# A change to a kernel

A Trainium2 kernel in raw Bass. Each change is traced through the code before it is run; then its result is given, and at the end why.

## The inputs

From the reference program:

~~~python
D_MODEL = 2048
BATCH = 1
SEQ = 256
DEPTH = 1
CHUNK = 64
PLE_DIM = 256
DN_HEADS = 16
DN_HEAD_DIM = 128
DN_WIDTH = DN_HEADS * DN_HEAD_DIM
SHORT_CONV = 4
CONV_CH = D_MODEL
CONV_KERNEL = 31
N_BRANCHES = 2
EPS = 1e-6
IN_SIZES = (3 * DN_WIDTH,
            DN_WIDTH,
            DN_HEADS,
            DN_HEADS,
            2 * CONV_CH,
            CONV_CH,
            N_BRANCHES * D_MODEL)
IN_COLS = sum(IN_SIZES)
N_HEADS = 16
QK_NOPE_DIM = 128
ROPE_DIM = 64
V_HEAD_DIM = 128
Q_LORA_RANK = 512
KV_LORA_RANK = 512
MLA_WIDTH = N_HEADS * V_HEAD_DIM
CONV_WIDTH = D_MODEL
CONV_K = 3
ROPE_THETA = 10000.0
RMS_EPS = 1e-6
BLOCK_Q = 128
IN_SPLIT = [
    Q_LORA_RANK,
    KV_LORA_RANK,
    ROPE_DIM,
    MLA_WIDTH,
    CONV_WIDTH,
    CONV_WIDTH,
    CONV_WIDTH,
    CONV_WIDTH,
    D_MODEL,
    D_MODEL,
]
IN_TOTAL = sum(IN_SPLIT)
_drawn_inputs = setup_inputs
def setup_inputs(seed=0):
    out = dict(first_inputs(seed))
    for name, value in second_inputs(seed + 1).items():
        if name != "x":
            out[name + "_2"] = value
    return out
def setup_inputs(seed=0):
    import zlib
    import numpy as np
    out = dict(_drawn_inputs(seed))
    spreads = {}
    factors = {'b_gate': 8.0,
     'b_dw': 2.892,
     'ln_b': 6.536,
     'pre_norm_g_2': 2.822,
     'q_a_norm_g_2': 8.0,
     'kv_a_norm_g_2': 8.0,
     'post_norm_g_2': 5.432}
    for name, (base, spread) in spreads.items():
        noise = np.random.default_rng([zlib.crc32(name.encode()), seed]).standard_normal(out[name].shape)
        drawn = base * np.exp(spread * noise) if base else spread * noise
        out[name] = __import__('jax').numpy.asarray(drawn.astype(out[name].dtype))
    for name, factor in factors.items():
        out[name] = (out[name] * factor).astype(out[name].dtype)
    return out
~~~

## The kernel

This version passes the check below. Parts that the changes do not touch are left out, as marked.

~~~python
from contextlib import ExitStack
import concourse.bass as bass
from concourse import mybir
ALU = mybir.AluOpType
ACT = mybir.ActivationFunctionType
AX = mybir.AxisListType
F32 = mybir.dt.float32
F32R = mybir.dt.float32r
I32 = mybir.dt.int32
P = 128
TOK = 256
TT = TOK // P
D = 2048
KT = D // P
NB = 512
NJ = D // NB
CT = NB // P
# ... lines 18 to 27 left out
HEADS, DK = 16, 128
SEQ_CHUNK = 64
GH = 4
TAPS = 31
LEVELS = 5
NCH = TOK // SEQ_CHUNK
SCAN = 2 * (NCH - 1)
CHUNK_ROWS = [slice(c * SEQ_CHUNK, (c + 1) * SEQ_CHUNK) for c in range(TOK // 2 // SEQ_CHUNK)]
SHORT = 4
PLE = 256
C_QKV = 0
C_Z = 3 * D
C_BA = C_Z + D
C_GLU = C_BA + 2 * HEADS
C_ZB = C_GLU + 2 * D
C_GATE = C_ZB + D
# ... lines 44 to 53 left out
C2_CIN = C2_ZM + D
C2_BG = C2_CIN + D
C2_CG = C2_BG + D
C2_ZC = C2_CG + D
C2_GM = C2_ZC + D
C2_GC = C2_GM + D
# ... lines 60 to 65 left out
N_ROWS = R_SC + 3 * SHORT
SQ_X, SQ_LN, SQ_MIX, SQ_PLE, SQ_X2, SQ_OUT = range(1, 7)
RSTD_X, RSTD_LN, RSTD_MIX, RSTD_PLE, RSTD_X2, RSTD_QA, RSTD_KV, RSTD_OUT = range(1, 9)
OP_HT, OP_X1, OP_H2, OP_LAT = 0, NJ, 2 * NJ, 3 * NJ
OP_M, OP_ATTN, OP_Y = 0, NJ, 2 * NJ
ROWS_X = TT
ROWS_PLE = ROWS_X + TT * NJ
TANH_ZB, TANH_Z, TANH_PLE, TANH_ZC, TANH_ZM = 0, NJ, 2 * NJ, 3 * NJ, 4 * NJ
MASK_IDENT, MASK_TRI, MASK_LVL, MASK_CAUSAL = range(1, 5)
# ... lines 75 to 81 stand in the diff
SLOTS = SLOT_SC + 2
AT_ROWS2 = N_ROWS % ROW_SLOT * KT
R2_QA, R2_KV, R2_DN, N_ROWS2 = 0, 4, 8, 9
# ... lines 85 to 92 stand in the diff
        self.kn, self.hn, self.bn = len(halves), sum(n for n, _ in halves), blocks
def plan():
    full = (2, HALF)
    order = [
        ("GLU0", 1, [full] * 4, 1),
        ("BA", 1, [(1, KT * 2 * HEADS)], 0),
# ... lines 99 to 109 left out
        ("KR", 1, [(1, KT * ROPE)], 0),
# ... lines 111 to 119 left out
    for name, iters, chunks, blocks in order:
        phases[name] = Phase(k, len(halves), b, iters, chunks, blocks)
        for _ in range(iters):
# ... lines 123 to 129 left out
class Chain:
    def __init__(self, eng, sem):
        self.eng, self.sem, self.n = eng, sem, 0
    def inc(self, ins):
        ins.then_inc(self.sem, 1)
        self.n += 1
# ... lines 136 to 141 left out
    def step(self):
        self.eng.sem_inc(self.sem, 1)
# ... lines 144 to 150 left out
def build_layer(nc, t, out):
# ... lines 152 to 154 left out
    def sem(name):
        if name not in sems:
            sems[name] = ctx.enter_context(nc.semaphore(name))
        return sems[name]
# ... lines 159 to 176 left out
    with ctx:
# ... lines 178 to 185 left out
        ones_mean = sb("ones_mean", [P, P])
# ... lines 187 to 209 left out
        with ExitStack() as st:
# ... lines 211 to 236 left out
            szT = s1("szT", [P, KT, TOK])
            lnsq = s1("lnsq", [P, CT, TOK])
            lnt = s1("lnt", [P, CT, TOK])
            luh, lul = s1("luh", [P, CT, TOK], F32R), s1("lul", [P, CT, TOK], F32R)
            var = s1("var", [P, TT])
            rows = s1("rows", [P, TOK])
            rdiag = s1("rdiag", [P, TT, P])
        with ExitStack() as st:
            s1 = lambda n, shape, dt=F32: sb(n, shape, dt, st)
            praw = s1("praw", [P, TT, NB])
            cpad = s1("cpad", [P, GH, SHORT - 1 + TOK])
            cy = s1("cy", [P, GH, TOK])
# ... lines 249 to 254 left out
            wq4 = s1("wq4", [P, 3, GH, SHORT])
# ... lines 256 to 315 left out
        X = ctx.enter_context(nc.psum_tensor("aux", [P, 4, NB], F32))
# ... lines 317 to 319 left out
        def used(ph, hl, i=0):
            return HL + ph.h0 + hl + 1 + i * ph.hn
        def freed(ph, bl, i=0):
# ... lines 323 to 325 left out
        def _(sp):
# ... lines 327 to 342 left out
            def rows(src):
                return src.rearrange("r (k c) -> (r k) c", c=P)
            def place(r, n):
                slot, at = divmod(r * KT, P)
                return crow[at:at + n * KT, slot]
            for r, name in ((R_GPRE, "g_pre"), (R_LNG, "ln_g"), (R_LNB, "ln_b")):
                sp.dma_start(place(r, 1), rows(t[name])).then_inc(sem("gains_rows_landed"), 16)
            sp.dma_start(place(R_GPRE2, 1), rows(t["pre_norm_g_2"].rearrange("(a n) -> a n", a=1))).then_inc(sem("gains_rows_landed"), 16)
            sp.dma_start(place(R_CW2, TAPS2), rows(t["conv_w_2"])).then_inc(sem("gains_rows_landed"), 16)
# ... lines 352 to 355 left out
            sp.dma_start(place(R_BDW, 1), rows(t["b_dw"])).then_inc(sem("rows_landed"), 16)
# ... lines 357 to 410 left out
        def _(pool):
# ... lines 412 to 416 left out
            pool.sem_inc(sem("mask_ready"), 1)
            c.link(g.memset(neg_half[:], -0.5))
            def rsqrt(dst, src, scale, ready, value, post=None, half=None, square=None):
                pool.wait_ge(ready, value)
                n = src.shape[-1]
                c.link(g.tensor_scalar(dst, src, scale, EPS, ALU.mult, ALU.add))
                c.link(g.tensor_tensor(dst, dst, neg_half[:, 0:1].to_broadcast([P, n]), ALU.pow))
                if post is not None:
                    c.link(g.tensor_scalar(dst, dst, post, None, ALU.mult))
                if half is not None:
                    c.inc(g.tensor_scalar(half, dst, 0.5, None, ALU.mult))
                    c.link(g.tensor_tensor(square, dst, dst, ALU.mult))
                pool.sem_inc(sem("rstd_ready"), 1)
            rsqrt(stat[:, 2:4], stat[:, 0:2], 1.0 / D, sem("square_ready"), SQ_X)
# ... lines 431 to 435 left out
            for m in (same, tri_incl, strict_lo):
# ... lines 437 to 440 left out
                c.link(g.affine_select(out=v, in_=v, compare_op=ALU.is_ge, fill=0.0, base=SEQ_CHUNK - 1,
                                       pattern=[[SEQ_CHUNK, P // SEQ_CHUNK], [0, SEQ_CHUNK]], channel_multiplier=-1))
# ... lines 443 to 447 left out
            for n in range(2):
                c.link(g.memset(half_ones[n * SEQ_CHUNK:(n + 1) * SEQ_CHUNK, n, :], 1.0))
            c.link(g.memset(ones_mean[:], 1.0 / D))
            pool.sem_inc(sem("mask_ready"), 1)
# ... lines 452 to 464 left out
            for rows_ in CHUNK_ROWS:
# ... lines 466 to 470 left out
            pool.sem_inc(sem("mask_ready"), 1)
            def bias(i):
                pool.dma_start(bgt[:, 0, :], t["b_gate"][0, bass.ds(i * NB, NB)].partition_broadcast(P)).then_inc(sem("bias_landed"), 16)
                pool.dma_start(bgt[:, 1, :], t["b_gate"][0, bass.ds(i * NB + D, NB)].partition_broadcast(P)).then_inc(sem("bias_landed"), 16)
# ... lines 475 to 478 left out
                                   tile[:].rearrange("p t n -> p (t n)")).then_inc(sem("gate_out"), 16)
            bias(0)
            c.restart()
            with pool.Fori(0, PH["GLU"].iters) as i:
                gates_out(i)
# ... lines 484 to 493 stand in the diff
            def inverse_norm(i, dst, src, n, post):
                pool.wait_ge(sem("qk_square"), i * 2 + (n + 1))
                c.step()
                c.link(g.tensor_scalar(dcol[:, dst], dcol[:, src], 0.25, EPS, ALU.mult, ALU.add))
# ... lines 498 to 508 left out
            def columns_k(i, first):
                heads = bass.ds(i * GH, GH)
                inverse_norm(i, 2, 9, 1, 0.5)
                if not first:
                    pool.wait_ge(sem("scan_ready"), i * SCAN)
                    c.step()
                c.link(g.tensor_copy(degl[:], egl[:, :, :, heads]))
                pool.sem_inc(sem("cols_ready"), 1)
            def delta_norm(d):
                pool.wait_ge(sem("o_square"), d + 1)
                c.step()
                c.link(g.tensor_scalar(dcol[:, 10], dcol[:, 11], 1.0 / DK, EPS, ALU.mult, ALU.add))
                c.link(g.tensor_tensor(dcol[:, 10], dcol[:, 10], neg_half[:, 0:1].to_broadcast([P, TT, GH]), ALU.pow))
                pool.sem_inc(sem("o_rstd"), 1)
# ... lines 523 to 528 left out
            def reload(src, dst, ph, i, q):
                pool.wait_ge(w_used, used(ph, ph.hn - 7 + 2 * q, i))
                for n, r in enumerate(dst):
                    pool.dma_start(r[:, CT * q:CT * (q + 1), :].rearrange("p a b -> p (a b)"), src[n, q]).then_inc(sem(f"operand_landed{q}"), 16)
            ln_out(0)
            ln_out(1)
# ... lines 535 to 541 left out
            pool.sem_inc(sem("zeros_ready"), 1)
# ... lines 543 to 586 left out
            for j in range(NJ):
# ... lines 588 to 590 left out
                if j == 1:
                    rsqrt(stat[:, 6:8], stat[:, 4:6], 1.0 / D, sem("square_ready"), SQ_MIX)
            rsqrt(stat[:, 10:12], stat[:, 8:10], 0.25 / D, sem("square_ready"), SQ_PLE, post=0.5)
            pool.wait_ge(sem("op_ready"), OP_H2 - OP_X1 + NJ)
            pool.dma_start(tok(x2_dram), mix[:]).then_inc(sem("x2_out"), 16)
            rsqrt(stat[:, 14:16], stat[:, 12:14], 1.0 / D, sem("square_ready"), SQ_X2, half=stat[:, 40:42], square=stat[:, 42:44])
# ... lines 597 to 600 left out
            pool.sem_inc(sem("mask_ready"), 1)
            rsqrt(stat[:, 48:50], stat[:, 44:46], 1.0 / LORA, acc_free[0], freed(PH["QA"], 0))
            rsqrt(stat[:, 50:52], stat[:, 46:48], 1.0 / LORA, acc_free[1], freed(PH["KVA"], 0))
            pool.sem_inc(sem("ost_free"), 1)
            pool.sem_inc(sem("ct_free"), 1)
            c.restart()
            with pool.Fori(0, NJ) as i:
# ... lines 608 to 611 left out
                pool.sem_inc(sem("ost_free"), 1)
# ... lines 613 to 618 left out
                pool.sem_inc(sem("ct_free"), 1)
# ... lines 620 to 630 left out
            rsqrt(stat[:, 62:64], stat[:, 60:62], 1.0 / D, sem("square_ready"), SQ_OUT)
        @block.scalar
        def _(act):
            c = Chain(act, sem("act_order"))
            A = nc.scalar.activation
            def split(h, i=0, hn=0, kn=0):
# ... lines 637 to 641 left out
                nc.scalar.copy(w_hi[:, h % HL, 0:n], raw[:, k % RAW, x * HALF:x * HALF + n]).then_inc(hi_ready, 1)
            def ahead(ph, hl, i=0):
                split(ph.h0 + hl + LEAD, i, ph.hn, ph.kn)
            def sig(ins, name, value):
                ins.then_inc(sem(name), 1)
                act.wait_ge(sem(name), value)
# ... lines 648 to 650 left out
            def x_scaled(q):
                A(xt[:, 0, q * NB:(q + 1) * NB], xt[:, 0, q * NB:(q + 1) * NB], ACT.Copy, scale=stat[:, 2:3]).then_inc(sem("xn0_ready"), 1)
            def stationary_hi(dst, kt, bank, scale_col, tr_sem, tr_value, hi_sem, hi_value):
                act.wait_ge(tr_sem, tr_value)
                c.inc(A(dst[:, kt], X[:, bank, 0:TOK], ACT.Copy, scale=scale_col[0]))
                sig(A(dst[:, kt + 1], X[:, bank, TOK:2 * TOK], ACT.Copy, scale=scale_col[1]), hi_sem, hi_value)
# ... lines 657 to 668 left out
            def decays_softplus():
# ... lines 670 to 674 left out
                act.sem_inc(sem("table_ready"), 1)
            def decays_exp():
                act.wait_ge(sem("small_done"), SMALL_DECAYS)
# ... lines 678 to 680 left out
                act.sem_inc(sem("table_ready"), 1)
            def decays_kend():
                act.wait_ge(sem("prep_ready"), PREP_KEND)
                c.link(A(kend[:], kend[:], ACT.Exp))
                act.sem_inc(sem("table_ready"), 1)
            def rope_sines():
# ... lines 687 to 689 left out
                act.sem_inc(sem("table_ready"), 1)
# ... lines 691 to 763 left out
            def szT_copy(j):
                act.wait_ge(sem("zT_tr"), j + 1)
                for q in range(2):
                    sig(A(szT[:, j * CT + 2 * q:j * CT + 2 * q + 2], X[:, 2 + q].rearrange("p (a b) -> p a b", a=2), ACT.Copy, scale=0.25),
                        "szT_ready", 2 * j + q + 1)
            def z_steps(hl):
                if at_block(hl, 0) is not None:
                    z_block(at_block(hl, 0))
                if at_block(hl, 3) is not None:
                    szT_copy(at_block(hl, 3))
            for hl in range(ph.hn):
# ... lines 775 to 782 stand in the diff
                for n, (evac, _, pad, (_, conv_end), silu, back) in enumerate(OWN):
                    if hl == back + 1 and n < 2:
                        dst = (qtok, ktok)[n]
                        act.wait_ge(sem("tok_tr"), i * 3 + (n + 1))
                        if not first:
                            act.wait_ge(sem(("qT_tr", "kT_tr")[n]), i * 2)
                        c.inc(nc.scalar.copy(dst[:, 0].rearrange("p h d -> p (h d)"), X[:, 2]))
                        sig(nc.scalar.copy(dst[:, 1].rearrange("p h d -> p (h d)"), X[:, 3]), "tok_ready", i * 2 + (n + 1))
                        sig(A(cy[:].rearrange("p h n -> p (h n)"), dst[:].rearrange("p t h d -> p (t h d)"), ACT.Square),
                            "qk_sq", i * 2 + (n + 1))
                for n, (evac, _, pad, (_, conv_end), silu, back) in enumerate(OWN):
                    if hl == evac:
                        if n or not first:
                            act.wait_ge(sem("ch_tr"), i * 3 + n)
                        act.wait_ge(w_used, used(ph, 8 * n + 7, i))
                        for x in range(TT):
                            nc.scalar.copy(praw[:, x], acc[:, n % 2, x]).then_inc(acc_free[n % 2], 1)
                    if hl == pad:
                        act.wait_ge(sem("ch_tr"), i * 3 + (n + 1))
                        act.wait_ge(sem("conv4_done"), i * 3 + (n + 1))
                        b = OWN_BANKS[n]
                        c.inc(nc.scalar.copy(cpad[:, 0:2, SHORT - 1:], X[:, b].rearrange("p (a b) -> p a b", a=2)))
                        sig(nc.scalar.copy(cpad[:, 2:4, SHORT - 1:], X[:, b + 1].rearrange("p (a b) -> p a b", a=2)),
                            "cpad_ready", i * 3 + (n + 1))
                    if hl == silu:
                        act.wait_ge(sem("conv4_done"), i * 3 + (n + 2))
                        if n or not first:
# ... lines 810 to 815 stand in the diff
                for x in range(TT):
                    for h in range(GH):
                        ins = A(vb[:, x, h], X[:, 2 + x, h * DK:(h + 1) * DK], ACT.Copy, scale=dcol[:, 6, x, h:h + 1])
                        if (x, h) != (TT - 1, GH - 1):
                            c.inc(ins)
# ... lines 821 to 823 left out
            def bank_copies(dst, banks, tr, dv, name, per=2, at=0):
                for x in range(TT):
                    act.wait_ge(sem(tr), dv(per, at + x + 1))
                    sig(nc.scalar.copy(dst[:, x].rearrange("p h d -> p (h d)"), X[:, banks[x]]), name, dv(per, at + x + 1))
            def delta(hl, dv):
                if hl == 1:
                    bank_copies(kT, (0, 1), "kT_tr", dv, "kT_ready")
                if hl == 2:
                    act.wait_ge(sem("decay_done"), dv(1, 1))
                    sig(A(decT[:].rearrange("p t h i -> p (t h i)"), X[:, 0], ACT.Exp), "decT_ready", dv(1, 1))
                if hl == 4:
                    bank_copies(qT, (0, 1), "qT_tr", dv, "qT_ready")
                if hl == 5:
                    act.wait_ge(sem("tinv_tr"), dv(1, 1))
                    sig(nc.scalar.copy(tinv[:].rearrange("p t h i -> p (t h i)"), X[:, 2]), "tinv_ready", dv(1, 1))
# ... lines 839 to 841 left out
                if hl in (18, 20, 22, 24):
                    n = (hl - 18) // 2
                    x, rows = n // 2, slice(n % 2 * SEQ_CHUNK, (n % 2 + 1) * SEQ_CHUNK)
                    act.wait_ge(sem("o_done"), dv(4, n + 1))
                    sig(nc.scalar.copy(otok[rows, x].rearrange("p h d -> p (h d)"), X[rows, 1]), "o_ready", dv(4, n + 1))
                if hl == 25:
                    sig(A(osq[:].rearrange("p t h d -> p (t h d)"), otok[:].rearrange("p t h d -> p (t h d)"), ACT.Square), "o_sq", dv(2, 1))
                if hl == 27:
                    act.wait_ge(sem("o_rstd"), dv(1, 1))
                    for x in range(TT):
                        for h in range(GH):
                            ins = A(otok[:, x, h], otok[:, x, h], ACT.Copy, scale=dcol[:, 10, x, h:h + 1])
                            if (x, h) != (TT - 1, GH - 1):
                                c.inc(ins)
                    sig(ins, "o_sq", dv(2, 2))
                if hl == 30:
                    act.wait_ge(sem("oT_tr"), dv(1, 1))
                    for q in range(2):
# ... lines 860 to 872 stand in the diff
                        ins = A(lnsq[:, a], y[:, kt], ACT.Identity, scale=pc[:, kt, R_LNG:R_LNG + 1], bias=pc[:, kt, R_LNB:R_LNB + 1])
                    else:
                        ins = A(lnt[:, a], y[:, kt], ACT.Tanh, scale=lnh[:, kt, 0:1], bias=lnh[:, kt, 1:2])
                    ins.then_inc(sem("ln_value"), 1)
            def ln_square(q, tile):
                act.wait_ge(sem("ln_centered"), q + 1)
                if q >= 2:
                    act.wait_ge(sem("ln_sq_used"), q - 1)
                sig(A(tile[:].rearrange("p a b -> p (a b)"), y[:, CT * q:CT * (q + 1)].rearrange("p a b -> p (a b)"), ACT.Square), "ln_sq", q + 1)
            for hl in range(ph.hn):
                ahead(ph, hl)
# ... lines 884 to 904 stand in the diff
            c.restart()
            with act.Fori(1, NJ) as i:
                dv = lambda per, n: i * per + (n - per)
                for hl in range(ph.hn):
                    ahead(ph, hl, i)
                    delta(hl, dv)
                    own(ph, hl, i, False)
# ... lines 912 to 919 left out
            def transposed_hi(banks, dst, tr, tr_value, name, value, scale):
                act.wait_ge(sem(tr), tr_value)
                for q in range(2):
                    sig(A(dst(q), X[:, banks[q]].rearrange("p (a b) -> p a b", a=2), ACT.Copy, scale=scale), name, value - 1 + q)
# ... lines 924 to 931 left out
            def evac_square(dst, ssq, scratch, ph, bl, i, scale=lambda x: 1.0):
                s = (ph.b0 + bl) % 2
                act.wait_ge(w_used, used(ph, 8 * bl + 7, i))
                for x in range(TT):
                    c.link(A(dst(x), acc[:, s, x], ACT.Copy, scale=scale(x)))
                for x in range(TT):
                    A(scratch(x), dst(x), ACT.Square, accum_out=ssq(x)).then_inc(acc_free[s], 1)
                act.wait_ge(acc_free[s], freed(ph, bl, i))
            act.wait_ge(sem("small_done"), SMALL_P)
            sig(nc.scalar.copy(pTh[:].rearrange("p a b -> p (a b)"), X[:, 2]), "p_hi", 1)
# ... lines 942 to 953 left out
            for hl in range(ph.hn):
                ahead(ph, hl)
                if hl % 2:
                    act.wait_ge(w_used, used(ph, hl))
                    for s in range(2):
                        for x in range(TT):
                            nc.scalar.copy(e[:, x, (hl - 1 + s) * NB:(hl + s) * NB], acc[:, s, x]).then_inc(acc_free[s], 1)
            def stationary_block(dst, j, base, scale=lambda kt: 1.0):
                act.wait_ge(sem("op_tr"), base - OP_X1 + j + 1)
                bank0 = 2 * (j % 2)
                for q in range(2):
                    for a in range(2):
                        kt = CT * j + 2 * q + a
# ... lines 967 to 1021 left out
            def heads_evac(dst, bl, i, n=NB):
                act.wait_ge(w_used, used(ph, 2 * bl + 1, i))
                for x in range(TT):
                    nc.scalar.copy(dst(x), acc[:, bl % 2, x, 0:n]).then_inc(acc_free[bl % 2], 1)
# ... lines 1026 to 1029 left out
            with act.Fori(0, ph.iters) as i:
                for hl in range(ph.hn):
# ... lines 1032 to 1051 left out
                    if hl == 16:
                        act.wait_ge(w_used, used(ph, 15, i))
                        for x in range(TT):
                            A(cg[:, x], acc[:, 0, x], ACT.Copy, scale=rstd2(x)).then_inc(acc_free[0], 1)
# ... lines 1056 to 1110 left out
        def _(dve):
# ... lines 1112 to 1114 left out
            def sig(ins, name, value):
                ins.then_inc(sem(name), 1)
                dve.wait_ge(sem(name), value)
            def split(h, i=0, hn=0):
# ... lines 1119 to 1122 left out
                V.tensor_tensor(w_lo[:, h % HL, 0:n], raw[:, k % RAW, x * HALF:x * HALF + n],
                                w_hi[:, h % HL, 0:n].bitcast(F32), ALU.subtract).then_inc(lo_ready, 1)
# ... lines 1125 to 1135 left out
            def gated(dst, tanh, s, done, free):
                dve.wait_ge(w_used, done)
                for x in range(TT):
                    V.scalar_tensor_tensor(dst(x), tanh(x), 1.0, acc[:, s, x], ALU.add, ALU.mult).then_inc(acc_free[s], 1)
                dve.wait_ge(acc_free[s], free)
            dve.sem_inc(lo_ready, LO_CREDIT)
            c.inc(V.memset(upad[:, :, 0:TAPS - 1], 0.0))
            c.wait()
            dve.sem_inc(sem("conv_done"), 1)
# ... lines 1145 to 1150 left out
            sig(V.tensor_tensor(stat[:, 0:2], stat[:, 40:42], stat[:, 42:44], ALU.add), "square_ready", SQ_X)
            dve.wait_ge(sem("rows_tr"), TR_GAINS)
            c.link(V.tensor_copy(pc[:, :, R_LNG:R_LNG + N_GAINS], X[:, 3, 0:N_GAINS * KT].rearrange("p (r k) -> p k r", k=KT)))
            dve.sem_inc(sem("prep_ready"), 1)
# ... lines 1155 to 1157 left out
            def rope_angles():
# ... lines 1159 to 1169 left out
                dve.sem_inc(sem("prep_ready"), 1)
# ... lines 1171 to 1175 left out
            def columns():
# ... lines 1177 to 1183 left out
                dve.sem_inc(sem("prep_ready"), 1)
# ... lines 1185 to 1205 left out
            def decays_in():
# ... lines 1207 to 1215 left out
                dve.sem_inc(sem("prep_ready"), 1)
            def decays_log():
# ... lines 1218 to 1222 left out
                dve.sem_inc(sem("prep_ready"), 1)
            def decays_end():
# ... lines 1225 to 1229 left out
                dve.sem_inc(sem("prep_ready"), 1)
# ... lines 1231 to 1235 left out
            def gate_bias(kind, ph, bl, i, value):
                dve.wait_ge(sem("bias_landed"), 32 * value)
                dve.wait_ge(w_used, used(ph, 8 * bl + 7, i))
                for x in range(TT):
                    V.tensor_tensor((gtA, gtB)[kind][:, x], acc[:, kind, x], bgt[:, kind, :], ALU.add).then_inc(acc_free[kind], 1)
# ... lines 1241 to 1272 left out
            with dve.Fori(0, ph.iters) as i:
                steps = [(k, a, i) for k in range(1, TAPS) for a in range(CT)]
                tap.apart = CT
                for hl in range(ph.hn):
# ... lines 1277 to 1285 left out
                    conv_steps(steps, hl, 4, 31)
                c.wait()
                dve.sem_inc(sem("conv_done"), 1)
# ... lines 1289 to 1291 left out
            LAST = NJ - 1
            steps = [(k, a, LAST) for k in range(1, TAPS) for a in range(CT)]
            tap.apart = CT
            for hl in range(ph.hn):
# ... lines 1296 to 1305 left out
                conv_steps(steps, hl, 4, 44)
            gate_bias(1, ph, 1, 0, NJ)
            ph = PH["ZB"]
            def z_gate(j):
                dve.wait_ge(sem("tanh_ready"), TANH_ZB + j + 1)
                gated(lambda x: sz0[:, x], lambda x: th0[:, x], j % 2, used(PH["ZB"], 8 * j + 7), freed(PH["ZB"], j))
# ... lines 1312 to 1321 stand in the diff
                ahead(ph, hl)
                if at_block(hl, 1) is not None:
                    z_gate(at_block(hl, 1))
                conv_steps(steps, 16 + hl, 4, 44)
                if 16 + hl == 44:
                    c.wait()
# ... lines 1328 to 1346 stand in the diff
                                c.inc(V.tensor_scalar(cy[:, h], win, w, None, ALU.mult))
                            else:
                                c.inc(V.scalar_tensor_tensor(cy[:, h], win, w, cy[:, h], ALU.mult, ALU.add))
                    if hl == conv_end:
                        c.wait()
                        dve.sem_inc(sem("conv4_done"), 1)
                    if hl == silu:
                        dve.wait_ge(sem("cth_ready"), i * 3 + (n + 1))
                        sig(V.scalar_tensor_tensor(flat(cth), flat(cth), 1.0, flat(cy), ALU.add, ALU.mult), "s_ready", i * 3 + (n + 1))
                    if hl == back + 2 and n < 2:
                        dve.wait_ge(sem("qk_sq"), i * 2 + (n + 1))
                        sig(V.tensor_reduce(col(8 + n), cy[:].rearrange("p a n -> p (a n)").rearrange("p (m d) -> p m d", d=DK), AX.X, ALU.add),
                            "qk_square", i * 2 + (n + 1))
                if hl == 31:
                    dve.wait_ge(sem("cols_ready"), i + 1)
                    c.link(V.tensor_tensor(th(ktok), th(ktok), over(col(2), DK), ALU.mult))
                    c.link(V.tensor_tensor(th(kb), th(ktok), over(col(3), DK), ALU.mult))
                    dve.sem_inc(sem("kb_ready"), 1)
# ... lines 1365 to 1367 left out
            def delta(hl, dv):
                if hl == 0:
                    sig(V.tensor_tensor(th(gm), rep(tri_c[:], TC2), over(col(7), SEQ_CHUNK), ALU.mult), "gm_ready", dv(1, 1))
# ... lines 1371 to 1381 left out
                if hl == 3:
# ... lines 1383 to 1387 left out
                    sig(V.tensor_tensor(th(uinv), rep(ident_c[:], TC2), th(xs), ALU.subtract), "uinv_ready", dv(1, 1))
# ... lines 1389 to 1396 left out
                for l in range(LEVELS):
# ... lines 1398 to 1400 left out
                    if hl == 7 + 2 * l:
                        dve.wait_ge(sem("ly_done"), dv(LEVELS, l + 1))
                        if l < LEVELS - 1:
# ... lines 1404 to 1407 left out
                            ins = V.tensor_tensor(early(th(tinv)), early(th(tinv)), early(chunks(2)), ALU.subtract)
                        else:
                            for r in CHUNK_ROWS:
                                ins = V.tensor_tensor(th(uwide)[r, :, r], th(uinv)[r], chunks(0)[r], ALU.subtract)
# ... lines 1412 to 1415 left out
                for n in range(NCH):
                    x, rows = n // 2, slice(n % 2 * SEQ_CHUNK, (n % 2 + 1) * SEQ_CHUNK)
                    if hl == 17 + 2 * n and n:
                        dve.wait_ge(sem("scan_done"), dv(SCAN, 2 * n))
                        v = us[rows, x].rearrange("p h d -> p (h d)")
                        sig(V.tensor_tensor(v, v, X[rows, 0], ALU.subtract), "scan_ready", dv(SCAN, 2 * n))
                    if hl == 18 + 2 * n and n < NCH - 1:
# ... lines 1423 to 1425 left out
                        else:
                            for h in range(GH):
                                ins = V.scalar_tensor_tensor(state[:, h], state[:, h], degl[:, x, n % 2, h:h + 1],
                                                             X[:, 0, h * DK:(h + 1) * DK], ALU.mult, ALU.add)
# ... lines 1430 to 1433 left out
                if hl == 25:
                    dve.wait_ge(sem("o_sq"), dv(2, 1))
                    sig(V.tensor_reduce(col(11), th(osq), AX.X, ALU.add), "o_square", dv(1, 1))
# ... lines 1437 to 1439 left out
                if hl == 31:
                    for q in range(2):
                        dve.wait_ge(sem("oT_hi"), dv(2, q + 1))
                        sig(V.scalar_tensor_tensor(ol[:, 2 * q:2 * q + 2], X[:, q].rearrange("p (a b) -> p a b", a=2), pc2[:, R2_DN:R2_DN + 1],
                                                   oh[:, 2 * q:2 * q + 2].bitcast(F32), ALU.mult, ALU.subtract), "oT_lo", dv(2, q + 1))
            dve.wait_ge(sem("gate_out"), 32 * NJ)
            dve.wait_ge(sem("mask_ready"), MASK_LVL)
            c.link(V.memset(cpad[:, :, 0:SHORT - 1], 0.0))
            dve.sem_inc(sem("conv4_done"), 1)
# ... lines 1449 to 1462 stand in the diff
                        c.inc(V.tensor_scalar(rdiag[:, x], ident[:], var[:, x:x + 1], float(D), ALU.mult, ALU.mult))
                    c.wait()
                    dve.sem_inc(sem("rdiag_ready"), 1)
                if hl in LN_NORM:
                    ln_norm(LN_NORM.index(hl))
# ... lines 1468 to 1478 stand in the diff
                dv = lambda per, n: i * per + (n - per)
                for hl in range(ph.hn):
                    ahead(ph, hl, i)
                    delta(hl, dv)
                    own(ph, hl, i)
# ... lines 1484 to 1487 left out
            def branch_b(j):
# ... lines 1489 to 1491 left out
                dve.sem_inc(sem("gy_ready"), 1)
# ... lines 1493 to 1498 left out
            def merge(j):
# ... lines 1500 to 1502 left out
                sig(V.tensor_tensor(mtmp, mtmp, gy[:, :, j * NB:(j + 1) * NB], ALU.add), "m_ready", OP_M + j + 1)
            def merged_lo(hi, lo, j, base):
                for q in range(2):
                    dve.wait_ge(sem("m_hi"), 2 * (base + j) + q + 1)
                    kt = slice(CT * j + 2 * q, CT * j + 2 * q + 2)
                    sig(V.scalar_tensor_tensor(lo[:, kt], X[:, q].rearrange("p (a b) -> p a b", a=2), 0.5,
                                               hi[:, kt].bitcast(F32), ALU.mult, ALU.subtract), "m_lo", 2 * (base + j) + q + 1)
# ... lines 1510 to 1517 left out
            sig(V.tensor_tensor(flat(pTl), X[:, 2], flat(pTh).bitcast(F32), ALU.subtract), "p_lo", 1)
# ... lines 1519 to 1534 left out
            sig(V.tensor_reduce(stat[:, 4:6], squares(16), AX.X, ALU.add), "square_ready", SQ_MIX)
# ... lines 1536 to 1555 left out
            def ple(j):
                js = slice(j * NB, (j + 1) * NB)
                dve.wait_ge(sem("tanh_ready"), TANH_PLE + j + 1)
                for x in range(TT):
                    V.scalar_tensor_tensor(e[:, x, js], pth[:, x], 1.0, e[:, x, js], ALU.add, ALU.mult).then_inc(acc_free[j % 2], 1)
                dve.wait_ge(acc_free[j % 2], freed(ph, j))
                dve.sem_inc(sem("ple_gated"), 1)
# ... lines 1563 to 1577 left out
            sig(V.tensor_reduce(stat[:, 8:10], squares(24), AX.X, ALU.add), "square_ready", SQ_PLE)
# ... lines 1579 to 1608 left out
                    sig(V.tensor_reduce(stat[:, 12:14], squares(32), AX.X, ALU.add), "square_ready", SQ_X2)
# ... lines 1610 to 1640 left out
            with dve.Fori(0, ph.iters) as i:
                for hl in range(ph.hn):
# ... lines 1643 to 1645 left out
                    if hl == 5:
# ... lines 1647 to 1651 left out
                        dve.sem_inc(sem("qr_ready"), 1)
# ... lines 1653 to 1675 left out
                    if hl in (27, 28):
                        dve.wait_ge(sem("u2_ready"), i + 1)
                        steps = [(k, a) for k in range(TAPS2) for a in range(CT)]
# ... lines 1679 to 1696 left out
                dve.sem_inc(sem("c_ready"), 1)
# ... lines 1698 to 1754 left out
            sig(V.tensor_reduce(stat[:, 60:62], squares(52), AX.X, ALU.add), "square_ready", SQ_OUT)
# ... lines 1756 to 1763 left out
        def _(pe):
            T = nc.tensor
            r1, r2 = (r1h, r1l), (r2h, r2l)
            def gemm(ph, hl, i, ops, kt0, bl, start, stop, n=NB, off=0, kts=2):
# ... lines 1768 to 1772 left out
                for k in range(kts):
                    at = slice(k * NB + off, k * NB + off + n)
# ... lines 1775 to 1803 left out
            pe.sem_inc(w_used, HL)
# ... lines 1805 to 1807 left out
            T.transpose(X[:, 3, 0:n], crow[0:n, SLOT_GAINS], ident[0:n, 0:n]).then_inc(sem("rows_tr"), 1)
# ... lines 1809 to 1819 left out
            def rows_transposed():
# ... lines 1821 to 1825 left out
                T.transpose(X[:, 1, P:P + n], crow[0:n, SLOT_SC + 1], ident[0:n, 0:n]).then_inc(sem("rows_tr"), 1)
            def log_decays():
                pe.wait_ge(sem("mask_ready"), MASK_TRI)
                pe.wait_ge(sem("prep_ready"), PREP_GLOG)
                for x in range(TT):
                    T.matmul(X[:, 3, 64 + x * HEADS:64 + (x + 1) * HEADS], tri_incl[:], glog[:, x], start=True, stop=True)
                    T.matmul(X[:, 3, 96 + x * HEADS:96 + (x + 1) * HEADS], same[:], glog[:, x], start=True, stop=True)
                    for n in range(2):
                        at = 128 + (2 * x + n) * HEADS
                        ins = T.matmul(X[:, 3, at:at + HEADS], half_ones[:, n, :], glog[:, x], start=True, stop=True)
                ins.then_inc(sem("small_done"), 1)
# ... lines 1837 to 1842 left out
            for hl in range(ph.hn):
                pe.wait_ge(sem("op_lo"), 2 * OP_HT + hl + 1)
                model_half(ph, hl, 0, r1)
                if hl + 2 < KT // 2:
# ... lines 1847 to 1862 left out
                    if hl == 2:
                        u_transposed(ph, i)
            ph = PH["GT3"]
            for hl in range(ph.hn):
                model_half(ph, hl, 0, r1)
# ... lines 1868 to 1873 stand in the diff
            for hl in range(ph.hn):
                model_half(ph, hl, 0, r1)
                if at_block(hl, 2) is not None:
                    z_transposed(at_block(hl, 2))
# ... lines 1878 to 1885 stand in the diff
                    if hl == to_channels:
                        pe.wait_ge(acc_free[n % 2], freed(ph, n, i))
                        if n == 1:
                            pe.wait_ge(sem("tok_ready"), i * 2 + 1)
                        channels_first(cols(praw), OWN_BANKS[n]).then_inc(sem("ch_tr"), 1)
                    if hl == back:
                        pe.wait_ge(sem("s_ready"), i * 3 + (n + 1))
                        pf = cth[:].rearrange("p a b -> p (a b)")
                        for x in range(TT):
                            for h in range(GH):
                                ins = T.transpose(X[:, 2 + x, h * DK:(h + 1) * DK], pf[:, h * TOK + x * P:h * TOK + (x + 1) * P], ident[:])
                        ins.then_inc(sem("tok_tr"), 1)
            PAIRS = [(x, h) for x in range(TT) for h in range(GH)]
            def per_chunk(bank, lhsT, rhs):
                for m, (x, h) in enumerate(PAIRS):
                    for r in CHUNK_ROWS:
                        ins = T.matmul(X[r, bank, m * SEQ_CHUNK:(m + 1) * SEQ_CHUNK], lhsT(x, h, r), rhs(x, h, r), start=True, stop=True)
# ... lines 1903 to 1907 left out
            def per_head_tr(bank, src, name=None):
                for x, h in PAIRS:
                    ins = T.transpose(X[:, bank + x, h * P:(h + 1) * P], src[:, x, h], ident[:])
# ... lines 1911 to 1913 left out
            def delta(hl, dv, i=None):
# ... lines 1915 to 1919 left out
                if hl == 1:
                    pe.wait_ge(sem("kT_ready"), dv(2, 2))
                    pe.wait_ge(sem("gm_ready"), dv(1, 1))
                    T.matmul(X[:, 0], strict_lo[:], gm[:].rearrange("p t h i -> p (t h i)"), start=True, stop=True).then_inc(sem("decay_done"), 1)
# ... lines 1924 to 1954 left out
                if hl == 15:
                    pe.wait_ge(sem("inv_ready"), dv(LEVELS, LEVELS))
                    pe.wait_ge(sem("k_scaled"), dv(1, 1))
                    for x, h in PAIRS:
                        ins = T.matmul(X[:, x, h * P:(h + 1) * P], uwide[:, x, h], vb[:, x, h], start=True, stop=True)
                        if h == GH - 1:
                            ins.then_inc(sem("uw_done"), 1)
                    for x, h in PAIRS:
                        ins = T.matmul(X[:, 2 + x, h * P:(h + 1) * P], kbe[:, x, h], uwide[:, x, h], start=True, stop=True)
                        if h == GH - 1:
                            ins.then_inc(sem("uw_done"), 1)
                for n in range(NCH):
                    x, rows = n // 2, slice(n % 2 * SEQ_CHUNK, (n % 2 + 1) * SEQ_CHUNK)
                    hs = [slice(h * DK, (h + 1) * DK) for h in range(GH)]
                    if hl == 16 + 2 * n and n:
                        pe.wait_ge(sem("scan_ready"), dv(SCAN, 2 * n - 1))
                        for h in range(GH):
                            ins = T.matmul(X[:, 0, hs[h]], wT[:, x, h], state[:, h], start=True, stop=True)
                        ins.then_inc(sem("scan_done"), 1)
                    if hl == 17 + 2 * n:
# ... lines 1975 to 1979 left out
                        for h in range(GH):
                            if n:
                                T.matmul(X[:, 1, hs[h]], qdT[:, x, h], state[:, h], start=True, stop=False)
                            ins = T.matmul(X[:, 1, hs[h]], qkT[:, x, h], us[:, x, h], start=n == 0, stop=True)
                        ins.then_inc(sem("o_done"), 1)
                        if n < NCH - 1:
                            for h in range(GH):
                                ins = T.matmul(X[:, 0, hs[h]], ke[rows, x, h], us[rows, x, h], start=True, stop=True)
# ... lines 1988 to 1990 left out
                    channels_first(lambda x, a: otok[:, x, a], 0).then_inc(sem("oT_tr"), 1)
            for hl in range(ph.hn):
                model_half(ph, hl, 0, r1)
                if hl == 2:
                    z_transposed(NJ - 1)
# ... lines 1996 to 2006 stand in the diff
                        ins = T.matmul(X[:, 1, x * P:(x + 1) * P], ones_mean[:], rdiag[:, x], start=True, stop=True)
                    ins.then_inc(sem("small_done"), 1)
                own(ph, hl, 0)
            for i in range(1, NJ):
                dv = lambda per, n: (i - 1) * per + n
                for hl in range(ph.hn):
# ... lines 2013 to 2019 left out
                    own(ph, hl, i)
# ... lines 2021 to 2039 left out
            for a in range(PLE // P):
                for x in range(TT):
                    ins = T.transpose(X[:, 2, a * TOK + x * P:a * TOK + (x + 1) * P], ptok[:, x, a * P:(a + 1) * P], ident[:])
            ins.then_inc(sem("small_done"), 1)
# ... lines 2044 to 2052 left out
            for hl in range(ph.hn):
                n, kt = divmod(hl, 2)
# ... lines 2055 to 2215 left out
~~~

## The check

Each version is built for the chip and then run in the instruction-level simulator with its race detector on. The run must end, and the outputs must be finite and agree with the reference within bounds. A version can fail by a data race, a semaphore race, a deadlock, NaN or inf, wrong values, a read of memory that it has not written, or a refusal by the build. The simulator fills memory that was never written with NaN and refuses most reads of bytes that still belong to an earlier tile.

## Change 1, to the kernel above

~~~diff
--- before.py
+++ after.py
@@ -75,7 +75,7 @@
 PREP_GPRE, PREP_NARROW, PREP_BA, PREP_PC, PREP_GLOG, PREP_KEND, PREP_ANGLE = range(1, 8)
 TABLE_SOFTPLUS, TABLE_EXP, TABLE_KEND, TABLE_SIN = range(1, 5)
 TR_GAINS, TR_NARROW, TR_ROWS = range(1, 4)
-SMALL_DECAYS, SMALL_MEAN, SMALL_RSTD, SMALL_P = range(1, 5)
+SMALL_DECAYS, SMALL_SUM, SMALL_MEAN, SMALL_RSTD, SMALL_P = range(1, 6)
 ROW_SLOT = P // KT
 SLOT_GAINS, SLOT_SC = R_LNG // ROW_SLOT, R_SC // ROW_SLOT
 N_GAINS = R_CW2 + 3 - R_LNG
@@ -85,8 +85,10 @@
 OWN = ((8, 9, 10, (11, 14), 15, 16), (16, 18, 19, (20, 22), 23, 24), (24, 25, 26, (27, 29), 30, 31))
 OWN_BANKS = (2, 2, 0)
 LN_MEAN = 29
-LN_NORM = (6, 7, 8, 9)
-LN_VALUE, LN_SILU, LN_SPLIT = (7, 12, 17, 22), (11, 16, 21, 26), (13, 18, 23, 28)
+LN_NORM = (5, 6, 7, 8)
+LN_VALUE = (6, 6, 7, 8, 9, 10, 11, 12, 16, 16, 17, 18, 19, 20, 21, 22)
+LN_SILU, LN_GATE, LN_HI, LN_LO = (9, 15, 19, 23), (10, 16, 19, 24), (11, 17, 20, 25), (14, 18, 22, 26)
+PARTS = 64 / D
 class Phase:
     def __init__(self, k0, h0, b0, iters, halves, blocks):
         self.k0, self.h0, self.b0, self.iters = k0, h0, b0, iters
@@ -484,10 +486,8 @@
                 pool.wait_ge(sem("gate_out"), 32 * i + 32)
                 bias(i + 1)
             gates_out(3)
-            rsqrt(var[:], var[:], 1.0, sem("square_ready"), SQ_LN)
+            rsqrt(var[:], var[:], 1.0 / PARTS, sem("square_ready"), SQ_LN)
             def ln_out(q):
-                pool.wait_ge(sem("ln_silu"), q + 1)
-                g.tensor_tensor(lnt[:], lnt[:], szT[:, CT * q:CT * (q + 1)], ALU.mult).then_inc(sem("ln_out"), 1)
                 pool.wait_ge(sem("ln_lo"), q + 1)
                 for n, tile in ((0, luh), (1, lul)):
                     pool.dma_start(uT_dram[n, q], tile[:].rearrange("p a b -> p (a b)")).then_inc(sem("uT_out"), 16)
@@ -775,8 +775,11 @@
                 ahead(ph, hl)
                 z_steps(hl)
                 if hl == LN_MEAN + 1:
+                    act.wait_ge(sem("small_done"), SMALL_SUM)
+                    sig(nc.scalar.copy(rows[:], X[:, 0, 0:TOK]), "rows_ready", 1)
+                if hl == LN_MEAN + 2:
                     act.wait_ge(sem("small_done"), SMALL_MEAN)
-                    sig(nc.scalar.copy(rows[:], X[:, 0, 0:TOK]), "rows_ready", 1)
+                    sig(A(rows[:], X[:, 1, 0:TOK], ACT.Copy, scale=1.0 / PARTS), "rows_ready", 2)
             def z_steps_end(hl):
                 z_steps(PH["ZB"].hn + hl)
             def own(ph, hl, i, first):
@@ -810,6 +813,17 @@
                             act.wait_ge(sem("tok_tr"), i * 3 + n)
                         sig(A(cth[:].rearrange("p t n -> p (t n)"), cy[:].rearrange("p h n -> p (h n)"), ACT.Tanh, scale=0.5),
                             "cth_ready", i * 3 + (n + 1))
+            def first_taps(hl):
+                for n, (_, _, _, (conv, _), _, _) in enumerate(OWN):
+                    if hl == conv - 1:
+                        act.wait_ge(sem("wq_ready"), 1)
+                        if n:
+                            act.wait_ge(sem("qk_square"), n)
+                        for h in range(GH):
+                            ins = A(cy[:, h], cpad[:, h, 0:TOK], ACT.Copy, scale=wq4[:, n, h, 0:1])
+                            if h < GH - 1:
+                                c.inc(ins)
+                        sig(ins, "tap0_ready", n + 1)
             def values(i):
                 act.wait_ge(sem("tok_tr"), i * 3 + 3)
                 act.wait_ge(sem("cols_ready"), i + 1)
@@ -860,13 +874,12 @@
                         sig(A(oh[:, 2 * q:2 * q + 2], X[:, q].rearrange("p (a b) -> p a b", a=2), ACT.Copy, scale=pc2[:, R2_DN:R2_DN + 1]),
                             "oT_hi", dv(2, q + 1))
             ph = PH["QKVZ"]
-            def ln_value(q, n):
+            def ln_value(step):
+                q, n = divmod(step, 4)
                 if n == 0:
                     act.wait_ge(sem("ln_norm"), q + 1)
                     if q:
                         act.wait_ge(sem("ln_silu"), q)
-                if n == 2 and q:
-                    act.wait_ge(sem("ln_lo"), q)
                 for a in (2 * n % CT, 2 * n % CT + 1):
                     kt = CT * q + a
                     if n < 2:
@@ -884,21 +897,25 @@
                 if hl < 4:
                     z_steps_end(hl)
                 own(ph, hl, 0, True)
+                first_taps(hl)
                 if hl < 2:
                     ln_square(2 * hl, lnsq)
                     ln_square(2 * hl + 1, lnt)
+                if hl == 2:
+                    act.wait_ge(sem("ln_sq_used"), NJ)
+                    sig(nc.scalar.copy(lnt[:, 0], X[:, 0, 0:TOK]), "ln_sq", NJ + 1)
                 if hl == 5:
                     act.wait_ge(sem("small_done"), SMALL_RSTD)
-                    sig(nc.scalar.copy(rows[:], X[:, 1, 0:TOK]), "rows_ready", 2)
-                if hl in LN_SPLIT:
-                    q = LN_SPLIT.index(hl)
+                    sig(nc.scalar.copy(rows[:], X[:, 1, 0:TOK]), "rows_ready", 3)
+                if hl in LN_HI:
+                    q = LN_HI.index(hl)
                     act.wait_ge(sem("ln_out"), q + 1)
                     if q:
                         act.wait_ge(sem("uT_out"), 32 * q)
-                    sig(nc.scalar.copy(luh[:].rearrange("p a b -> p (a b)"), lnt[:].rearrange("p a b -> p (a b)")), "ln_hi", q + 1)
-                for q, at in enumerate(LN_VALUE):
-                    if at <= hl < at + 4:
-                        ln_value(q, hl - at)
+                    sig(nc.scalar.copy(luh[:].rearrange("p a b -> p (a b)"), y[:, CT * q:CT * (q + 1)].rearrange("p a b -> p (a b)")), "ln_hi", q + 1)
+                for step in range(4 * NJ):
+                    if hl == LN_VALUE[step]:
+                        ln_value(step)
             values(0)
             z_tanh(ph, 0)
             act.wait_ge(sem("uT_out"), 32 * NJ)
@@ -1312,10 +1329,10 @@
             q4 = lambda tile, q: tile[:, CT * q:CT * (q + 1)]
             row4 = rep(rows[:], CT)
             def ln_centered(q):
-                dve.wait_ge(sem("rows_ready"), 1)
+                dve.wait_ge(sem("rows_ready"), 2)
                 V.tensor_tensor(q4(y, q), q4(y, q), row4, ALU.subtract).then_inc(sem("ln_centered"), 1)
             def ln_norm(q):
-                dve.wait_ge(sem("rows_ready"), 2)
+                dve.wait_ge(sem("rows_ready"), 3)
                 dve.wait_ge(sem("ln_centered"), NJ)
                 V.tensor_tensor(q4(y, q), q4(y, q), row4, ALU.mult).then_inc(sem("ln_norm"), 1)
             for hl in range(ph.hn):
@@ -1328,19 +1345,22 @@
                     dve.sem_inc(sem("conv_done"), 1)
                 if hl == LN_MEAN + 2:
                     ln_centered(0)
-                    ln_centered(1)
             c.restart()
             ph = PH["QKVZ"]
-            def own(ph, hl, i):
+            def own(ph, hl, i, tap0=0):
                 if hl == 0:
                     for n in range(3):
                         c.link(V.tensor_copy(wq4[:, n], pc[:, bass.ds(i * GH, GH), R_SC + n:N_ROWS:3]))
+                    if tap0:
+                        dve.sem_inc(sem("wq_ready"), 1)
                 for n, (_, _, _, (conv, conv_end), silu, back) in enumerate(OWN):
                     if hl == conv:
                         dve.wait_ge(sem("cpad_ready"), i * 3 + (n + 1))
+                        if tap0:
+                            dve.wait_ge(sem("tap0_ready"), n + 1)
                     if conv <= hl <= conv_end:
-                        steps, m = [(k, h) for k in range(SHORT) for h in range(GH)], conv_end - conv + 1
-                        for k, h in steps[16 * (hl - conv) // m:16 * (hl - conv + 1) // m]:
+                        steps, m = [(k, h) for k in range(tap0, SHORT) for h in range(GH)], conv_end - conv + 1
+                        for k, h in steps[len(steps) * (hl - conv) // m:len(steps) * (hl - conv + 1) // m]:
                             c.wait(GH - 1)
                             win, w = cpad[:, h, k:k + TOK], wq4[:, n, h, k:k + 1]
                             if k == 0:
@@ -1449,14 +1469,15 @@
             for hl in range(ph.hn):
                 ahead(ph, hl)
                 if hl == 0:
+                    ln_centered(1)
                     ln_centered(2)
                     ln_centered(3)
                 if hl == 1:
                     z_gate(NJ - 1)
-                own(ph, hl, 0)
-                if hl == 2:
-                    dve.wait_ge(sem("ln_sq_used"), NJ)
-                    sig(V.tensor_copy(var[:], X[:, 0:TT, 0]), "square_ready", SQ_LN)
+                own(ph, hl, 0, 1)
+                if hl == 3:
+                    dve.wait_ge(sem("ln_sq_used"), NJ + 1)
+                    sig(V.tensor_copy(var[:], X[:, 0:TT, TOK]), "square_ready", SQ_LN)
                 if hl == 4:
                     dve.wait_ge(sem("rstd_ready"), RSTD_LN)
                     for x in range(TT):
@@ -1468,11 +1489,14 @@
                 if hl in LN_SILU:
                     q = LN_SILU.index(hl)
                     dve.wait_ge(sem("ln_value"), 2 * CT * (q + 1))
-                    sig(V.scalar_tensor_tensor(lnt[:], lnt[:], 1.0, lnsq[:], ALU.add, ALU.mult), "ln_silu", q + 1)
-                if hl in LN_SPLIT:
-                    q = LN_SPLIT.index(hl)
+                    sig(V.scalar_tensor_tensor(q4(y, q), lnt[:], 1.0, lnsq[:], ALU.add, ALU.mult), "ln_silu", q + 1)
+                if hl in LN_GATE:
+                    q = LN_GATE.index(hl)
+                    sig(V.tensor_tensor(q4(y, q), q4(y, q), q4(szT, q), ALU.mult), "ln_out", q + 1)
+                if hl in LN_LO:
+                    q = LN_LO.index(hl)
                     dve.wait_ge(sem("ln_hi"), q + 1)
-                    sig(V.tensor_tensor(lul[:], lnt[:], luh[:].bitcast(F32), ALU.subtract), "ln_lo", q + 1)
+                    sig(V.tensor_tensor(lul[:], q4(y, q), luh[:].bitcast(F32), ALU.subtract), "ln_lo", q + 1)
             z_silu(ph, 0)
             c.restart()
             with dve.Fori(1, NJ) as i:
@@ -1868,6 +1892,9 @@
                 if hl == 2:
                     u_transposed(ph, 0)
             ph = PH["ZB"]
+            def part_sums(tile, kt):
+                r = CHUNK_ROWS[kt % 2]
+                return T.matmul(X[r, 0, 0:TOK], ones_mean[:, 0:SEQ_CHUNK], tile, start=kt < 2, stop=kt >= KT - 2)
             def z_transposed(j):
                 pe.wait_ge(acc_free[j % 2], freed(PH["ZB"], j))
                 channels_first(cols(sz0), 2).then_inc(sem("zT_tr"), 1)
@@ -1878,8 +1905,11 @@
                 if hl == LN_MEAN:
                     pe.wait_ge(sem("conv_done"), NJ + 1)
                     for kt in range(KT):
-                        ins = T.matmul(X[:, 0, 0:TOK], ones_mean[:], y[:, kt], start=kt == 0, stop=kt == KT - 1)
+                        ins = part_sums(y[:, kt], kt)
                     ins.then_inc(sem("small_done"), 1)
+                if hl == LN_MEAN + 1:
+                    pe.wait_ge(sem("rows_ready"), 1)
+                    T.matmul(X[:, 1, 0:TOK], ones_mean[:], rows[:], start=True, stop=True).then_inc(sem("small_done"), 1)
             ph = PH["QKVZ"]
             def own(ph, hl, i):
                 for n, (_, to_channels, _, _, _, back) in enumerate(OWN):
@@ -1996,11 +2026,14 @@
                 if hl < 2:
                     for q, tile in ((2 * hl, lnsq), (2 * hl + 1, lnt)):
                         pe.wait_ge(sem("ln_sq"), q + 1)
-                        for x in range(TT):
-                            for a in range(CT):
-                                ins = T.matmul(X[:, x, 0:1], tile[:, a, x * P:(x + 1) * P], ones_mean[:, 0:1],
-                                               start=q == 0 and a == 0, stop=q == NJ - 1 and a == CT - 1)
+                        for a in range(CT):
+                            ins = part_sums(tile[:, a], CT * q + a)
                         ins.then_inc(sem("ln_sq_used"), 1)
+                if hl == 2:
+                    pe.wait_ge(sem("ln_sq"), NJ + 1)
+                    for x in range(TT):
+                        ins = T.matmul(X[:, x, TOK:TOK + 1], lnt[:, 0, x * P:(x + 1) * P], ones_mean[:, 0:1], start=True, stop=True)
+                    ins.then_inc(sem("ln_sq_used"), 1)
                 if hl == 4:
                     pe.wait_ge(sem("rdiag_ready"), 1)
                     for x in range(TT):
~~~

### Trace

1. Diff by hunk.
 - Constants: SMALL_SUM = 2, so MEAN 3, RSTD 4, P 5. New LN_* tables; PARTS = 64/2048 = 1/32.
 - Pool: `rsqrt(var…)` scale becomes 32; the `ln_silu` wait and szT multiply leave `ln_out`.
 - ACT in ZB: two `rows` copies at hl 30 and 31.
 - ACT `first_taps`: writes `cy`, reads `cpad` and `wq4`; sems `wq_ready`, `tap0_ready`.
 - ACT `ln_value`: one step index, `ln_lo` wait gone. The `lnt[:, 0]` copy is added; `luh` comes from `y`.
 - DVE: `rows_ready` thresholds 2 and 3; `ln_centered(1)` moves to QKVZ; `own` starts at tap 1; var read at column TOK; silu, gate and lo work in `y`.
 - PE: `part_sums` into bank 0 halves; finishing matmuls into bank 1, and column 256 of banks 0 and 1.

2. Mean arithmetic. `part_sums` puts even kt in partitions 0-63 and odd kt in 64-127. Each row holds S_even/2048 or S_odd/2048. Multiplying by `ones_mean` adds 64 equal rows of each half and divides by 2048: mean × 64/2048 = mean × PARTS. ACT scales by 1/PARTS = 32, giving the mean. The variance gets the same factor, and pool's scale of 32 is applied before EPS. Numbers agree.

3. Do the two open groups in bank 0 clear each other? kt=0 and kt=1 both have start=True. The Trainium skill's PSUM page limits the clear to the bank and the 32-partition quadrants written; rows 0-63 and 64-127 are disjoint quadrants. kt=2..15 have start False, stop at 14 and 15. For squares, kt = 4q+a runs 0..15 across q=0..3 with the same flags, so q=1..3 accumulate. Operands are K=128, M=64, N=256, F32, with output starting at partition 0 or 64, both legal column positions. Closed.

4. Does only the last part_sums increment suffice? The TensorE page states that matmuls complete in program order, so kt=15's increment covers kt=14 even though they sit in different column tiles.

5. ZB handshake. PE hl 29: waits `conv_done` 5 (one memset, three loop trips, one at step 44), then small_done 2. ACT hl 30 waits 2, copies bank 0, rows_ready 1. PE hl 30 waits 1, writes bank 1, small_done 3. ACT hl 31 waits 3, writes `rows` after PE has read it, rows_ready 2. DVE hl 31 waits 2. No cycle appears: each wait names an earlier step of another engine, and `ahead` comes before it. Body lines of `ahead` and `split` are partly left out, so their lookahead is not counted. Earlier bank 1 users are partly left out too; the conv_done wait follows the convolution fed by the transposes.

6. Small counter. PE increments: log_decays 1, sum 2, mean 3, rstd 4, p 5. The five names match.

7. Squares and var. ACT ln_sq 1..4 as before. ACT hl 2 waits ln_sq_used 4, so PE has finished reading lnt for q=3; it copies bank 0 into `lnt[:, 0]`, ln_sq 5. PE hl 2 waits 5, then writes column 256 of banks 0 and 1; this start=True touches bank 0 after ACT read it. ln_sq_used 5. DVE hl 3 waits 5 and reads exactly `X[:, 0:TT, TOK]`. z_transposed at hl 2 uses banks 2 and 3. The rdiag matmul rewrites bank 1 at hl 4 only after `rdiag_ready`, past DVE's var read. The next lnt write is ln_value at hl 6, behind `ln_norm` and thus behind PE's read.

8. rows third use: ACT hl 5 overwrites `rows` after SMALL_RSTD; ACT already waited `ln_centered` 4 in ln_square(3), so DVE's reads of the mean are finished. ln_norm at 5..8 waits rows_ready 3, one ACT step from the same hl, which depends on PE hl 4 and DVE hl 4. No cycle.

9. first_taps, hl 10, 19, 26 (conv is 11, 20, 27; pad is the same 10, 19, 26). It stands after `own`, so `cpad_ready` has been waited. `wq4` is covered by `wq_ready`, raised after the linked copies at DVE hl 0. The zero prefix is covered by the conv4_done wait at pad. Is `cy` free? For n=1 the last user is the DVE reduce at hl 18, qk_square 1; for n=2 the reduce at hl 26, qk_square 2, fed by ACT Square at hl 25. ACT hl 26 waits on DVE hl 26, whose own work there needs only qk_sq 2 and ln_hi 4 (ACT hl 25). No cycle. For n=0 any earlier DVE user is behind wq_ready.

10. DVE taps. Waits cpad_ready and tap0_ready n+1; 12 steps, k from 1: three per hl over 11-14, four per hl over 20-22 and 27-29. `c.wait(GH - 1)` still makes the tap four places back complete for the same head. ACT's four Copy activations with a [P,1] scale are a form used elsewhere; the strict FIFO of ScalarE makes the last increment cover the other three. Tap 0 at loop trips i≥1 keeps tap0=0 and the original multiply.

11. LayerNorm pipeline.
 - q=0: values ACT 6,6,7,8; ln_value 8; DVE silu 9, gate 10; ACT hi 11; DVE lo 14.
 - q=1: ACT 9 waits ln_silu 1 (DVE 9, which needs only ACT 8); values to 12; silu 15, gate 16; hi 17 waits uT_out 32 from lo 14; lo 18.
 - q=2: ACT 16 waits ln_silu 2 (DVE 15); to 18; silu and gate both at 19 in that order; hi 20 waits uT_out 64; lo 22.
 - q=3: ACT 19 waits ln_silu 3 (DVE 19); to 22; silu 23, gate 24; hi 25 waits uT_out 96; lo 26.
 
 Pool's lines between `ln_out(1)` and the later ones are left out, so its order there is not known; ln_out(0) and ln_out(1) stand together.

12. Is dropping the `ln_lo` wait safe? lo now reads `y`, and the only reader of what ln_value writes to lnt is silu, which ln_silu q covers. Silu writes y q after ln_value 8(q+1), so ACT has finished reading those tiles. DVE reads szT: the last szT_copy is ACT hl 3, waited by ACT itself, and ln_value from hl 6 carries that order to DVE. luh reuse waits 32·q, the full total of both DMAs of each earlier q; lul's write follows through ln_hi.

13. Value check: (tanh+1)·lnsq, then times szT, then hi and lo from y: the same product as before, with the multiply moved from pool to DVE. Both inputs are SBUF and start on partition 0.

14. Weighing. No fault follows from the printed lines. The riskiest new access is the pair of half-bank accumulation groups in bank 0; the per-quadrant clear with `start=kt < 2` on disjoint `CHUNK_ROWS` closes it. The next is `cy` shared between ACT and DVE, closed by `qk_square` and `tap0_ready`. Remaining doubt lies in pool's unseen order and buffer overlays. Forecast: it passes.

Verdict before the run: it passes the check (chance of passing: 82 in 100).

### Result

The version passed the check. It also gave the right result on a Trainium2 chip.

## Why change 1 passed

A near version deadlocked:

~~~text
DeadlockException: Deadlock detected!
simulate(): machine quiescent with 48 timeline(s) still parked — deadlock:
  core 0 I-1093: parked on SemWait { wait: SyncWait { sync_type: semaphore, id: 124, ant_name: Some("ln_lo"), wait_mode: sem_ge_imm, wait_value: Some(2), wait_reg: None }, receive_overhead_ns: 8 }
  core 0 I-17521: parked on SemWait { wait: SyncWait { sync_type: semaphore, id: 105, ant_name: Some("lo_ready"), wait_mode: sem_ge_reg, wait_value: None, wait_reg: Some("SP_tmp_371") }, receive_overhead_ns: 0 }
[cut]
~~~

From that version to this one:

~~~diff
--- before.py
+++ after.py
@@ -87,6 +87,6 @@
 LN_MEAN = 29
 LN_NORM = (5, 6, 7, 8)
-LN_VALUE = lambda step: 6 + step * 14 // 16
-LN_SILU, LN_GATE, LN_HI, LN_LO = (9, 15, 17, 21), (10, 16, 19, 23), (11, 17, 20, 24), (12, 18, 20, 24)
+LN_VALUE = (6, 6, 7, 8, 9, 10, 11, 12, 16, 16, 17, 18, 19, 20, 21, 22)
+LN_SILU, LN_GATE, LN_HI, LN_LO = (9, 15, 19, 23), (10, 16, 19, 24), (11, 17, 20, 25), (14, 18, 22, 26)
 PARTS = 64 / D
 class Phase:
@@ -915,5 +915,5 @@
                     sig(nc.scalar.copy(luh[:].rearrange("p a b -> p (a b)"), y[:, CT * q:CT * (q + 1)].rearrange("p a b -> p (a b)")), "ln_hi", q + 1)
                 for step in range(4 * NJ):
-                    if hl == LN_VALUE(step):
+                    if hl == LN_VALUE[step]:
                         ln_value(step)
             values(0)
~~~

The easiest place to break is the order between `LN_VALUE` and `LN_SILU`. The first step of block q runs `act.wait_ge(sem("ln_silu"), q)`. For q = 2 that value comes from DVE at half 15, after DVE's `own`. There `if hl == silu` waits for `cth_ready` 1, which ScalarE issues from its own half 15. So ScalarE may wait for `ln_silu` 2 only after that Tanh.

The near version used `6 + step * 14 // 16`. Step 8 gives 6 + 7 = 13, while its `LN_SILU` still has 15 for q = 1. ScalarE at 13 waits for DVE at 15, and DVE waits for ScalarE at 15: a cycle. The message does not name this pair. It shows waiters that likely lie downstream: `ln_lo` at 2, as in pool's `ln_out(1)`, and `lo_ready` on a register `SP_tmp_371`.

The passing tuple puts step 8 at 16, past the Tanh. Step 12 sits at 19 beside DVE's silu at 19, which needs only `ln_value` 24, reached at ScalarE half 18. The rule comes from the code: a wait on another engine must not stand before work which that engine needs first.

The trace in hindsight. The forecast was right. Step 11 decided it: "ACT 16 waits ln_silu 2 (DVE 15)" is the order that holds. It did not say that DVE 15 first needs `cth_ready` 1 from ScalarE 15, so the tight margin went unnamed, and step 14 put the risk in the half-bank groups.

Step 7 is false in "The next lnt write is ln_value at hl 6": steps 0 and 1, both at 6, take the `if n < 2` branch into `lnsq`; the first `lnt` write is step 2, at 7.

Step 10 leans on left-out `c.wait` lines and on FIFO order as completion order. The pass settles, for these runs, the doubts about pool's order and buffer overlays.

To carry over. When per-half schedule tables move work between two engines, list for each wait the half that raises it and every wait before that raise, and check that none of those needs a later half of the waiting engine.
